# A change to a kernel

A Trainium2 kernel in Tile. Each change is traced through the code before it is run; then its result is given, and at the end why.

## The inputs

From the reference program:

~~~python
D_MODEL = 1024
BATCH = 1
SEQ = 1024
DEPTH = 1
N_META = 16
GLA_WIDTH = D_MODEL // 2
GLA_HEADS = 4
GLA_DV = GLA_WIDTH // GLA_HEADS
GLA_DK = GLA_DV // 2
GLA_QK = GLA_HEADS * GLA_DK
GATE_RANK = 16
GATE_NORM = 16.0
CHUNK = 64
SUB = 16
CONV_CH = D_MODEL - GLA_WIDTH
CONV_K = 3
D_FF = 4 * D_MODEL
EPS = 1e-6
PROJ_SIZES = (GLA_QK, GLA_QK, GLA_WIDTH, GLA_WIDTH, GATE_RANK, CONV_CH, CONV_CH, CONV_CH)
PROJ_WIDTH = 2 * GLA_QK + 2 * GLA_WIDTH + GATE_RANK + 3 * CONV_CH
_first_inputs = first_inputs
_narrow_inputs = first_inputs
HEAD_DIM = 64
W_FOX = (D_MODEL * 3 // 8) // HEAD_DIM * HEAD_DIM
N_HEADS_FOX = W_FOX // HEAD_DIM
CONV_CH_2 = D_MODEL // 4
W_DIL = D_MODEL - W_FOX - CONV_CH_2
N_HEADS_DIL = W_DIL // HEAD_DIM
DILATION_PAIRS = ((128, 1), (512, 4), (2048, 16))
CONV_K_2 = 31
FFN_CONV_K = 3
D_FF_2 = ((8 * D_MODEL // 3 + 127) // 128) * 128
Q_BLOCK = 128
OFF_QA = 0
OFF_KA = OFF_QA + W_FOX
OFF_VA = OFF_KA + W_FOX
OFF_FA = OFF_VA + W_FOX
def setup_inputs(seed=0):
    out = dict(first_inputs(seed))
    for name, value in second_inputs(seed + 1).items():
        if name != "x":
            out[name + "_2"] = value
    for name, value in third_inputs(seed + 2).items():
        if name != "x":
            out[name + "_3"] = value
    return out
def setup_inputs(seed=0):
    import zlib
    import numpy as np
    out = dict(_drawn_inputs(seed))
    spreads = {}
    factors = {'norm1_pre_3': 3.638, 'norm1_post_3': 3.91, 'b_pool_3': 3.636}
    for name, (base, spread) in spreads.items():
        noise = np.random.default_rng([zlib.crc32(name.encode()), seed]).standard_normal(out[name].shape)
        drawn = base * np.exp(spread * noise) if base else spread * noise
        out[name] = jnp.asarray(drawn.astype(out[name].dtype))
    for name, factor in factors.items():
        out[name] = (out[name] * factor).astype(out[name].dtype)
    return out
~~~

## The kernel

This version passes the check below. Parts that the changes do not touch are left out, as marked.

~~~python
from contextlib import ExitStack
import numpy as np
import concourse.bass as bass
import concourse.tile as tile
from concourse import mybir
F32 = mybir.dt.float32
F32R = mybir.dt.float32r
BF16 = mybir.dt.bfloat16
U8 = mybir.dt.uint8
AF = mybir.ActivationFunctionType
ALU = mybir.AluOpType
PSUM = bass.MemoryType.PSUM
DRAM = bass.MemoryType.DRAM
P = 128
D = 1024
T = 1024
KT = 8
NM = 16
EPS = 1e-6
NEG = -1e30
# ... lines 21 to 37 left out
def _cols(w):
    k, n = w.shape
    return np.ascontiguousarray(w.reshape(k // P, P, n // P, P).transpose(2, 1, 0, 3))
def _pairs(w):
    n = w.shape[1]
    return np.ascontiguousarray(w.reshape(4, 2, P, n).transpose(0, 2, 1, 3))
def _feat(a):
    return np.ascontiguousarray(a.T.reshape(KT, P, a.shape[0]).transpose(1, 0, 2))
def lay_out(i):
# ... lines 47 to 49 left out
    sm = np.zeros((P, NS), np.float32)
# ... lines 51 to 54 left out
    q, k, v, g, gr, cb, cc, cx = np.split(w, np.cumsum([256, 256, 512, 512, 16, 512, 512]), axis=1)
    a["w1_v"] = _pairs(np.concatenate([v, gr], 1))
    a["w1_qk"] = np.concatenate([_cols(k), _cols(q)])
    a["w1_g"] = _cols(g)
    a["w1_c"] = np.ascontiguousarray(
        np.stack([_cols(cc), _cols(cx), _cols(cb)], 1).reshape(12, P, KT, P))
# ... lines 61 to 65 left out
    o = np.cumsum([384, 384, 384, 6, 384, 384, 384, 256])
    qa, ka, va, fa, qb, kb, vb, gv, gg = np.split(w, o, axis=1)
    a["w2_g"] = np.ascontiguousarray(np.stack([_cols(gv), _cols(gg)], 1).reshape(4, P, KT, P))
    a["w2_va"] = _pairs(np.concatenate([va, fa], 1))
    a["w2_vb"] = _pairs(vb)
    a["w2_qk"] = np.ascontiguousarray(np.concatenate([
        np.stack([_cols(qa), _cols(ka)], 1).reshape(6, P, KT, P),
        np.stack([_cols(qb), _cols(kb)], 1).reshape(6, P, KT, P)]))
# ... lines 74 to 76 left out
    a["w2_up"] = np.ascontiguousarray(np.stack([up[:22], up[22:]], 1).reshape(44, P, KT, P))
# ... lines 78 to 81 left out
    a["w3_u"] = np.concatenate([_cols(w[:, 1024:]), _cols(w[:, :512])])
    a["wsp"] = np.ascontiguousarray(i["w_spatial_3"].transpose(2, 0, 1))
    a["bsp"] = i["b_spatial_3"].reshape(1, 512)
    a["lnv"] = np.stack([i["ln_v_gain_3"], i["ln_v_bias_3"]])
    a["w_pool"] = np.ascontiguousarray(i["w_pool_3"].transpose(1, 0, 2))
    a["w3_out"] = _cols(i["w_out_3"])
    a["w3_up"] = _cols(i["w_fc1_3"])
    a["w3_down"] = i["w_fc2_3"].reshape(32, P, D)
    a["ident"] = np.eye(P, dtype=np.float32)
    r = np.arange(P)
    j, q_ = r[:, None], r[None, :]
    lv = [(j // (2 * m) == q_ // (2 * m)) & (j // m % 2 == 0) & (q_ // m % 2 == 1)
          for m in (32, 16, 8, 4, 2, 1)] + [j == q_]
    a["lvl"] = np.stack(lv, 1).astype(np.float32)
    a["tril"] = (j <= q_).astype(np.float32)
    def count(d):
        return sum(((d >= 0) & (d <= w) & (d % s == 0)).astype(np.float32)
# ... lines 99 to 106 stand in the diff
    a["rcnt"] = rc
    return a
class Unit:
    def __init__(self, ap, n, phase, kind="w", col=0):
        self.ap, self.n, self.phase, self.kind, self.col = ap, n, phase, kind, col
        self.hi = self.lo = self.raw = self.pool = self.grp = None
class Group:
    pass
class Stream:
    def __init__(self, k):
        self.k = k
        self.seq = []
        self.nd = self.ns = 0
        self.free = {"A": 4, "B": 0}
# ... lines 121 to 134 left out
    def load(self):
        u = self.seq[self.nd]
        u.at = -100.0
        if u.ap is not None:
            u.raw = self.raw()
            self.k.nc.sync.dma_start(out=u.raw[:, :u.n], in_=u.ap)
            u.at = self.k.pe
        self.nd += 1
    def ready(self, u):
        if u.kind == "ada":
            return self.k.ada_room()
        if u.kind == "g":
            return self.groom[u.col[0]]
# ... lines 148 to 151 left out
        elif self.free["A"]:
# ... lines 153 to 156 left out
    def _split(self):
# ... lines 158 to 167 left out
        elif u.kind == "g":
            j, i = u.col
            k.split(k.Hh[:, 4 * j + i, :T], k.Hl[:, 4 * j + i, :T], u.raw[:, :T])
        elif u.kind == "r":
            g.r1 = u.raw
        else:
# ... lines 174 to 181 left out
            elif u.kind == "b":
# ... lines 183 to 186 left out
            elif u.kind == "c":
                k.tt(g.r2[:, L], g.r2[:, L], g.r1[:, L], ALU.add)
                src = g.r2
            elif u.kind == "d":
# ... lines 191 to 198 left out
    def tick(self):
        self.k.ada_flush()
        if self.ns < self.nd and self.k.pe - self.seq[self.ns].at > self.LEAD:
# ... lines 202 to 212 left out
class Kern:
# ... lines 214 to 222 left out
    def col(self, name, j=0):
# ... lines 224 to 227 left out
    def pool(self, name, bufs=1, space=None, side="left"):
        es = ExitStack()
        kw = {"side": side} if space is None else {"space": space}
        if space is PSUM:
            kw["side"] = side
        p = es.enter_context(self.tc.tile_pool(name=name, bufs=bufs, **kw))
        self.stacks.append(es)
        return p, es
    def count(self, eng, out, fixed, per):
        self.clk[eng] = max(self.clk[eng], self.pe) + fixed + per * out.free_size()
    def after(self, extra):
        return -max(max(self.clk.values()), self.pe) - extra
    def tt(self, out, a, b, op, eng=None):
        eng = eng or self.nc.vector
        eng.tensor_tensor(out=out, in0=a, in1=b, op=op)
        self.count(eng, out, 0.06, 1.05e-3 if eng is self.nc.vector else 2.3e-3)
    def stt(self, out, a, s, b, op0, op1):
        self.count(self.nc.vector, out, 0.06, 1.15e-3)
        self.nc.vector.scalar_tensor_tensor(out=out, in0=a, scalar=s, in1=b, op0=op0, op1=op1)
    def ts(self, out, a, s1, s2, op0, op1, eng=None):
        self.count(eng or self.nc.vector, out, 0.06, 0.6e-3 if eng is None else 1.2e-3)
        (eng or self.nc.vector).tensor_scalar(out=out, in0=a, scalar1=s1, scalar2=s2, op0=op0, op1=op1)
    def act(self, out, in_, f, bias=0.0, scale=1.0, **kw):
        self.count(self.nc.scalar, out, 0.1, 0.83e-3)
        if f == AF.Copy:
            self.nc.scalar.activation(out, in_, f, scale=scale, **kw)
        else:
            self.nc.scalar.activation(out, in_, f, bias=bias, scale=scale, **kw)
    def mm(self, out, l, r, s, e, grp=False):
        self.nc.tensor.matmul(out, l, r, start=s, stop=e, skip_group_check=grp)
        self.pe += r.free_size() * (4 if r.dtype == F32 else 1) / 2400.0
    def dma(self, out, in_):
        self.nc.sync.dma_start(out=out, in_=in_)
    def spill(self, dst, src):
        self.dma(dst, src.bitcast(F32))
    def load_r(self, dst, src):
        self.dma(dst.bitcast(F32), src)
    def split(self, hi, lo, src, eng=None):
        self.act(hi, src, AF.Copy)
# ... lines 267 to 269 left out
        return self.mmps[-1].tile([P, 512], F32, tag="mm", name="mm")
# ... lines 271 to 284 left out
    def free(self, t):
        self.held = {p: x for p, x in self.held.items() if x is not t}
    def flex(self, mm=0, ax=0, **other):
# ... lines 288 to 292 left out
        for n, k in dict(mm=mm, **other).items():
# ... lines 294 to 304 left out
    def bg(self, gen):
        self.bgs.append(gen)
        self.due[gen] = 0.0
        return gen
    def fine(self, timed=True, force=()):
        for g in list(self.bgs):
            d = self.due[g]
            if (d is None and timed) or (d is not None and self.pe < d and g not in force):
                continue
            while True:
                r = next(g, self)
                if r is self:
# ... lines 317 to 319 left out
                if r is not None:
                    r = -r if r < 0 else max(d or 0.0, self.pe - 1.5) + r
                d = self.due[g] = r
                if d is None or d > self.pe:
# ... lines 324 to 326 left out
    def wait(self, *gens):
        n = 0
        while any(g in self.bgs for g in gens) if gens else self.bgs:
            n += 1
            self.fine(False, gens if gens and n % 20 else list(self.bgs))
            if not gens:
                self.W.tick()
    def drain(self):
        self.wait()
    def mm3(self, ps, whi, wlo, xhi, xlo, first, last, grp=False):
# ... lines 337 to 339 left out
    def fm(self, u, ps, c0, c1, ks=range(KT), first=True, last=True):
        n = len(ks)
        for i, k in enumerate(ks):
            if i == 4:
                self.step()
            elif i % 2 == 0 and i:
# ... lines 346 to 349 left out
    def tm(self, us, w, t0, t1, pieces, steps=(4,)):
        for k in range(KT):
            if k in steps:
                self.step()
            elif k % 2 == 0 and k:
                self.fine()
            u, o = self.W.get(us[k // 2]), (k % 2) * w
            hh, hl = self.Hh[:, k, t0:t1], self.Hl[:, k, t0:t1]
            for ps, c0, c1 in pieces:
                self.mm(ps, hh, u.hi[:, o + c0:o + c1], k == 0, False)
                self.mm(ps, hh, u.lo[:, o + c0:o + c1], False, False)
# ... lines 361 to 364 left out
        for i, (c0, c1) in enumerate(chunks):
# ... lines 366 to 373 left out
    def run_(self, gen):
        for _ in gen:
# ... lines 376 to 392 left out
    def row_bcast(self, r, ps, nt=4, p=P, w=P):
        for i in range(nt):
            self.mm(ps[:, i * w:(i + 1) * w], r[:w, i:i + 1].to_broadcast([w, P]), self.ident[:w, :w],
                    True, True)
    def var_rstd(self, ps, nt, dim, p=P):
# ... lines 398 to 413 left out
    def sq_add(self, acc, x, i, o=0, scale=1.0, eng=None):
        n = x.shape[-1]
        if i == 0 or i == KT - 1:
            d = o + 512 * (i > 0)
            self.act(acc[:, d:d + n], x, AF.Square, scale=scale)
        else:
            t = self.tp.tile([P, 512], F32, tag="t", name="sq")[:, :n]
            self.act(t, x, AF.Square, scale=scale)
# ... lines 422 to 425 left out
    def norm_apply(self, part, rows, g, shift=None, keep=False):
        half, c0, c1 = part
        n, o = c1 - c0, c0 - half * 512
        pool = self.nc.gpsimd
        def rest(k, t):
            hi, lo = self.Hh[:, k, c0:c1], self.Hl[:, k, c0:c1]
            if keep:
                if shift is not None:
# ... lines 434 to 436 left out
            elif shift is None:
                self.split(hi, lo, t, pool if k % 2 else None)
            elif k % 2:
# ... lines 440 to 445 left out
        for k in range(KT):
            x = self.X[half][:, k, o:o + n]
            t = x if keep else self.tp.tile([P, 512], F32, tag="t", name="nt")[:, :n]
# ... lines 449 to 455 left out
        half, c0, c1 = part
        n = c1 - c0
        yield self.after(first)
        ps = self.ax()
# ... lines 460 to 467 left out
        half, c0, c1 = part
        n, o = c1 - c0, c0 - half * 512
        yield self.after(2.0)
        ps = self.ax()
# ... lines 472 to 483 left out
    def keep_x(self, half):
        c = half * 512
        for k in (0, 4):
            self.dma(self.xd[:, k:k + 4, c:c + 512], self.X[half][:, k:k + 4])
    def load_x(self, a=None):
        for half in (0, 1):
            c = half * 512
            for k in (0, 4):
                self.dma(self.X[half][:, k:k + 4], (self.xd if a is None else a)[:, k:k + 4, c:c + 512])
    def scale_x(self, half, g1, first=0.0):
# ... lines 494 to 496 left out
        for k in range(KT):
            x = self.X[half][:, k]
# ... lines 499 to 501 left out
    def ada_room(self):
        return self.adap is not None and len(self.ada_pend) < 3
    def ada_unit(self, u):
        m = u.col
# ... lines 506 to 513 left out
    def ada_flush(self, wait=8.0):
        while self.ada_pend and self.pe >= self.ada_pend[0][2] + wait:
            m, acc, _ = self.ada_pend.pop(0)
            ps = self.ax()
            self.mm(ps[:, 0:1], acc, self.ones[:, 0:1], True, True)
            self.tt(self.mod[:, m:m + 1], ps[:, 0:1], self.col("b_ada_3", m), ALU.add)
# ... lines 520 to 522 left out
    def setup(self):
        nc = self.nc
        self.cst, _ = self.pool("cst")
        self.sm = self.cst.tile([P, NS], F32, name="smalls")
        self.ident = self.cst.tile([P, P], F32, name="ident")
# ... lines 528 to 534 left out
        self.smp, _ = self.pool("smp", 2)
        self.W = Stream(self)
        self.W.raws = [self.pool("raw%d" % i)[0] for i in (0, 1)]
        self.W.pools["A"], _ = self.pool("ringA", 4)
        self.Hp, _ = self.pool("Hp")
        self.Hh = self.Hp.tile([P, KT, T + NM], F32R, name="Hh")
        self.Hl = self.Hp.tile([P, KT, T + NM], F32R, name="Hl")
        self.drp, _ = self.pool("drp", 1, DRAM)
        self.mm2, _ = self.pool("mm2", 2, PSUM)
# ... lines 544 to 559 left out
        def ada(n):
            for _ in range(n):
                if self.na < 48:
                    W.add(a["w_ada"][self.na].rearrange("p a b -> p (a b)"), D, "ada", kind="ada",
                          col=self.na)
# ... lines 565 to 614 left out
    def open_x(self):
        xp, e1 = self.pool("xp", 1, None, "right")
        self.X = [xp.tile([P, KT, 512], F32, name="X%d" % h) for h in (0, 1)]
        self.tp, e2 = self.pool("tpx", 3, None, "right")
# ... lines 619 to 655 left out
    def proj(self, us, evac, tail, ks=range(KT), cut=0, need=None, limit=2):
# ... lines 657 to 670 left out
        for i, (m, c0, c1) in enumerate(order):
# ... lines 672 to 692 left out
    def ready(self, part):
        self.wait(*(self.norms[c // 256] for c in range(part[1], part[2], 256)))
# ... lines 695 to 714 left out
        for _, x, hi, lo in sorted(todo, key=lambda e: e[0]):
            self.split(hi, lo, x)
            yield 1.5
    def part7(self, u, o, piece, ps, first, last=True):
# ... lines 719 to 726 left out
    def up7(self, name):
# ... lines 728 to 736 left out
        def relu2(dst, src, m, t, scale=1.0):
# ... lines 738 to 745 left out
        def scratch():
            return self.tp.tile([P, 512], F32, tag="t", name="st")
# ... lines 748 to 767 left out
        self.wait(*self.norms.values())
        self.wait(pieces)
# ... lines 770 to 858 left out
    def down7(self, name, add, tail, quarters=False):
# ... lines 860 to 942 left out
        ps = self.ax()
# ... lines 944 to 959 left out
    def block1(self):
        nc, W, S, a = self.nc, self.W, self.S, self.a
        v = nc.vector
        self.flex(mm=2, ax=2)
# ... lines 964 to 1016 left out
        for t in range(9):
# ... lines 1018 to 1026 left out
            self.act(V[:n, t, :264], p0[:n, :264], AF.Copy)
# ... lines 1028 to 1036 left out
        def gates():
            lf = g1.tile([P, 7, P], F32, name="lf")
            self.dma(lf, a["lvl"])
# ... lines 1040 to 1046 left out
            for g in range(3):
                pt = self.ax()
                for t in range(4 * g, min(4 * g + 4, 9)):
                    n = P if t < 8 else NM
                    o = (t - 4 * g) * P
                    nc.tensor.transpose(pt[:NM, o:o + n], grt[:n, t], self.ident[:n, :n])
                n = 512 if g < 2 else NM
                self.act(grT[:, g * 512:g * 512 + n], pt[:NM, :n], AF.Copy)
                yield
            yield
            for j in range(2):
                for c0, c1 in self.CH3:
                    pz = self.ax()[:, :c1 - c0]
                    self.mm(pz, wg[:, j * P:(j + 1) * P], grT[:, c0:c1], True, True)
                    self.act(zt[:, j, c0:c1], pz, AF.Identity, bias=self.col("b_gate", j))
# ... lines 1062 to 1069 left out
            self.act(dec[:, :, 0:16, None], bl, AF.Exp)
            self.act(dec[:, :, 16:17], b[:, :, T + NM - 1:T + NM], AF.Exp)
            v.tensor_copy(lvl, lf)
        self.bg(gates())
        for j in range(2):
            self.run_(self.feat(S["qk1"][j], self.CH3,
                                lambda ps, c0, c1: self.act(kk[:, j, c0:c1], ps, AF.Copy)))
        for j in range(2):
            self.run_(self.feat(S["qk1"][2 + j], self.CH2,
                                lambda ps, c0, c1: self.act(q[:, j, c0:c1], ps, AF.Copy, scale=0.125)))
# ... lines 1080 to 1083 left out
        self.tp, tp_es = self.pool("tp1", 2)
# ... lines 1085 to 1087 left out
        self.bg(gla)
# ... lines 1089 to 1092 left out
        yd = [self.drp.tile([3, P, T], F32, name="yc%d" % i) for i in range(2)]
        for m in range(4):
            cct = cp.tile([P, T + NM], F32, tag="cc", name="cct")
            yt = cp.tile([P, T], F32, tag="yt", name="yt")
            cw = [self.col("conv_w", t * 4 + m) for t in range(3)]
            self.run_(self.feat(S["c1"][3 * m], self.CH3,
                                lambda ps, c0, c1: self.act(cct[:, c0:c1], ps, AF.Copy)))
# ... lines 1100 to 1102 left out
            self.act(yt, u[:, :T], AF.Copy, scale=cw[2])
# ... lines 1104 to 1107 left out
            def ev(ps, c0, c1):
                self.tt(yt[:, c0:c1], yt[:, c0:c1], ps, ALU.mult)
                if m == 3:
                    self.split(self.Hh[:, 7, c0:c1], self.Hl[:, 7, c0:c1], yt[:, c0:c1])
                    for j in range(3):
                        self.load_r(self.Hh[:, 4 + j, c0:c1], yd[0][j, :, c0:c1])
                        self.load_r(self.Hl[:, 4 + j, c0:c1], yd[1][j, :, c0:c1])
# ... lines 1115 to 1127 left out
        self.flex(mm=2, ax=2)
# ... lines 1129 to 1142 left out
    def gla(self, V, q, kk, b, sg, dec, lvl):
        nc = self.nc
        gw = self.gw
        kd = gw.tile([P, 2, NM], F32, tag="kdm", name="kdm", bufs=1)
        self.tt(kd, b[:, :, T + NM - 1:].to_broadcast([P, 2, NM]), b[:, :, T:], ALU.subtract)
        self.act(kd, kd, AF.Exp)
# ... lines 1149 to 1152 left out
        for p in range(2):
            nc.tensor.transpose(pt[:NM, p * P:(p + 1) * P], kd[:, p], self.ident)
        kdT = gw.tile([NM, 256], F32, tag="kdTm", name="kdTm", bufs=1)
        self.act(kdT, pt[:NM, :256], AF.Copy)
# ... lines 1157 to 1161 left out
        hs = gw.tile([P, 2, P], F32, tag="hs", name="hs", bufs=5)
# ... lines 1163 to 1169 left out
        def elem(gi, m):
            sl = slice(gi * 256, gi * 256 + 256)
            f = gw.tile([P, 2, 256], F32, tag="f", name="f", bufs=3)
            bl, br = half4(b[:, :, sl], m)
            fl, fr = half4(f, m)
            kl, _ = half4(kk[:, :, sl], m)
            _, qr = half4(q[:, :, sl], m)
            r = bl[:, :, :, m - 1:m].to_broadcast([P, 2, 128 // m, m])
            self.tt(fl, r, bl, ALU.subtract, nc.gpsimd)
            self.tt(fr, br, r, ALU.subtract, nc.gpsimd)
            self.act(f, f, AF.Exp)
# ... lines 1181 to 1188 left out
        def norm(po, vs, so, gi):
            for par in range(2):
                sq = self.tp.tile([P, 512], F32, tag="t", name="sq")
# ... lines 1192 to 1198 left out
            for par in range(2):
                pb = self.ax()
                self.row_bcast(r[:, 4 * par:4 * par + 4], pb)
                self.stt(so[par], so[par], self.col("gla_norm_w"), pb.rearrange("p (a b) -> p a b", b=256),
# ... lines 1203 to 1205 left out
        for gi in range(4):
# ... lines 1207 to 1213 left out
            def pairs(l, lh, rh):
                pa = [self.ap_.tile([P, 2, 2, P], F32, tag="pa", name="pa") for _ in range(2)]
# ... lines 1216 to 1226 left out
            qe = gw.tile([P, 2, 256], F32, tag="qe", name="qe", bufs=1)
            ke = gw.tile([P, 2, 256], F32, tag="ke", name="ke", bufs=1)
            self.act(qe, bg_, AF.Exp)
# ... lines 1230 to 1233 left out
            self.act(ke, ke, AF.Exp)
# ... lines 1235 to 1241 left out
            for i in range(2):
                pt = self.ax()
                for p in range(2):
                    nc.tensor.transpose(pt[:, p * P:(p + 1) * P], ke[:, p, i * P:(i + 1) * P], self.ident)
                kT = gw.tile([P, 256], F32, tag="kT", name="kT", bufs=1)
                self.act(kT, pt[:, :256], AF.Copy)
# ... lines 1248 to 1251 left out
                for c in range(2):
# ... lines 1253 to 1258 left out
                    hn = gw.tile([P, 2, P], F32, tag="hs", name="hs", bufs=5)
# ... lines 1260 to 1274 left out
            po = [self.ap_.tile([P, 2, 2, P], F32, tag="pa", name="po") for _ in range(2)]
# ... lines 1276 to 1290 left out
            self.bg(norm(po, vs, [sv[:, par, :, sl] for par in range(2)], gi))
            yield
    def block2(self):
        nc, W, S, a = self.nc, self.W, self.S, self.a
        v = nc.vector
        dr = self.drp
        qd = [dr.tile([6, P, T], F32, name="qd%d" % i) for i in range(4)]
        vd = [dr.tile([6, P, 8, P], F32, name="vd%d" % i) for i in range(2)]
        augA = dr.tile([6, 6, T], F32, name="augA")
        augB = dr.tile([6, 4, T], F32, name="augB")
        yd = [dr.tile([2, P, T], F32, name="yd%d" % i) for i in range(2)]
        yf = dr.tile([3, P, T], F32, name="yf")
        self.flex(mm=2, ax=2)
        if self.ffn_es:
            self.close_ffn()
        self.tp, tp_es = self.pool("tp2", 2)
# ... lines 1307 to 1316 left out
        def conv():
            for m in range(2):
                while done[0] <= m:
                    yield
                w = [self.col("conv_w_2", t * 2 + m) for t in range(31)]
                def mul(t, o):
                    self.act(o, yc[m][:, t:t + T], AF.Copy, scale=w[t])
                self.ts(ca[m], yc[m][:, 0:T], w[0], self.col("conv_b_2", m), ALU.mult, ALU.add)
# ... lines 1325 to 1327 left out
                for i, t in enumerate(range(1 + NP, 31)):
                    self.stt(ca[m], yc[m][:, t:t + T], w[t], ca[m], ALU.mult, ALU.add)
                    if todo and (NP - 1 - len(todo)) * nd <= i * (NP - 1):
                        s = cp.tile([P, T], F32, tag="s", name="cs", bufs=2)
# ... lines 1332 to 1338 left out
            for _ in range(5):
                yield
            for c0, c1 in self.CH2:
# ... lines 1342 to 1344 left out
                mu = self.tp.tile([P, 512], F32, tag="t", name="mu")
                self.act(mu, pm, AF.Copy, scale=1.0 / 256)
                ss = cp.tile([P, T], F32, tag="s", name="css", bufs=2)
# ... lines 1348 to 1360 left out
                for m in range(2):
                    x = ca[m][:, c0:c1]
                    self.stt(x, x, self.col("cnorm_g_2", m), pb, ALU.mult, ALU.mult)
                    self.act(x, x, AF.Silu, bias=self.col("cnorm_b_2", m))
# ... lines 1365 to 1370 left out
        self.bg(conv())
        for m in range(2):
            v.memset(yc[m][:, 0:30], 0.0)
        for half, (c0, c1) in enumerate(self.CH2):
            for j in range(4):
# ... lines 1376 to 1381 left out
                if j % 2 == 0:
                    self.act(y, ps, AF.Copy)
                else:
                    t = self.tp.tile([P, 512], F32, tag="t", name="sgm")
# ... lines 1386 to 1391 left out
            if not half and 1 in self.norms:
                self.wait(self.norms[1])
        self.close_x()
        def values(us, width, br):
            us = [W.get(u) for u in us]
            for t_ in range(8):
# ... lines 1398 to 1403 left out
                self.act(vst[:, :, 64:128], p3, AF.Copy)
                self.tt(vst[:, :, 0:64], p3, vst[:, :, 64:128].bitcast(F32), ALU.subtract)
                self.spill(vd[br][:, :, t_].rearrange("h p c -> p h c"), vst)
# ... lines 1407 to 1411 left out
        def qk(u, i, scale, dst):
            def ev(ps, c0, c1):
                hi, lo = hilo()
                self.act(hi, ps, AF.Copy, scale=scale)
                self.stt(lo, ps, scale, hi.bitcast(F32), ALU.mult, ALU.subtract)
                self.spill(qd[dst][i, :, c0:c1], hi)
                self.spill(qd[dst + 1][i, :, c0:c1], lo)
# ... lines 1419 to 1423 left out
        def forget():
# ... lines 1425 to 1430 left out
            self.dma(bf, a["b_forget"])
            v.memset(on.bitcast(F32), 1.0)
            yield
            for hf in range(2):
                pt = self.ax()
                for i in range(4):
                    nc.tensor.transpose(pt[:6, i * P:(i + 1) * P], zf[:, hf * 4 + i], self.ident)
# ... lines 1438 to 1442 left out
            self.act(h[2], cr, AF.Copy, scale=-1.0)
            self.stt(h[3], cr, -1.0, h[2].bitcast(F32), ALU.mult, ALU.subtract)
            for j in range(2):
                self.spill(augB[:, j], h[j])
                self.spill(augA[:, 2 + j], h[2 + j])
            for j in (2, 3):
                self.spill(augB[:, j], on)
            for j in (0, 1, 4, 5):
                self.spill(augA[:, j], on)
        self.open_ring("b2")
        self.run_(values(S["va2"], 390, 0))
        W.bphase = ()
        self.bg(forget())
        self.run_(pair(0))
        self.close_ffn()
        self.run_(pair(1))
        self.run_(pair(2))
        W.tick()
        self.drain()
        for e in (fp_es, cp_es):
            e.close()
        self.flex(ax=2, op_=1)
        def dense():
            yield from values(S["vb2"], 384, 1)
# ... lines 1467 to 1488 stand in the diff
                    t = self.tp.tile([P, 512], F32, tag="t", name="fi")
                    self.dma(t, yf[f, :, c0:c1])
                    yield 6.0
                    self.split(self.Hh[:, f, c0:c1], self.Hl[:, f, c0:c1], t)
        dg = dense()
        nd = 0
        i = 0
        self.fox_done = False
        for light in self.attention(at):
            i += light
            while nd < min(i * 0.21, 20):
                next(dg, None)
                nd += 1
            if nd == 20 and self.fox_done:
                nd += 1
                self.run_(dg)
                for m in range(2):
                    self.load_r(self.Hh[:, 6 + m, :T], yd[0][m])
                    self.load_r(self.Hl[:, 6 + m, :T], yd[1][m])
                self.bg(fox_in())
# ... lines 1509 to 1512 left out
        self.flex(mm=2, ax=2)
# ... lines 1514 to 1536 left out
        while half not in self.branches or self.branches[half] in self.bgs:
            self.fine(False, list(self.bgs))
    def attention(self, at):
        nc = self.nc
        sk, ep, yp = at["sk"], at["ep"], at["yp"]
        LAG = 4
        def load(h):
            br, hh = divmod(h, 6)
            pr, o = (h // 2), 64 * (h % 2)
            A1 = sk.tile([P, T], F32R, tag="A1", name="A1")
            A2 = sk.tile([70, T], F32R, tag="A2", name="A2")
            B1 = sk.tile([P, T], F32R, tag="B1", name="B1")
            B2 = sk.tile([70, T], F32R, tag="B2", name="B2")
            qh, ql, kh, kl = (t[pr, o:o + 64] for t in at["qd"])
            self.load_r(B1[0:64], qh)
            self.load_r(B1[64:128], qh)
            self.load_r(A1[0:64], kh)
            self.load_r(A1[64:128], kl)
            self.load_r(A2[0:64], kh)
            self.load_r(B2[0:64], ql)
            if br == 0:
# ... lines 1558 to 1564 stand in the diff
            nc.vector.memset(t[:, :, 128:VW].bitcast(F32), 1.0)
        def load_v(c):
            c["V"] = V[c["h"] % 2]
            self.load_r(c["V"][:, :, 0:P], at["vd"][c["br"]][c["h"] % 6])
        def scores(c, j):
            if j < 4:
                qt, c0, n = j, 0, (j + 1) * P
# ... lines 1572 to 1608 stand in the diff
            if kt < 4:
                ST += [(kt, kt * P, 512 - kt * P), (kt, 512, 512)]
            else:
# ... lines 1612 to 1633 stand in the diff
            e = c["e"].pop(0)
            ph = ep.tile([P, 512], F32R, tag="ph", name="ph", bufs=LAG)[:, :n]
            pl = ep.tile([P, 512], F32R, tag="pl", name="pl", bufs=LAG)[:, :n]
            self.split(ph, pl, e)
            c["p"].append((ph, pl))
        def pv(c, j):
            kt, q0, n = ST[j]
            ph, pl = c["p"].pop(0)
            if j == 0:
                c["O"] = [self.op_.tile([P, 512], F32, tag="o%d" % i, name="o%d" % i) for i in (0, 1)]
            half = q0 // 512
            o = c["O"][half][:, q0 % 512:q0 % 512 + n]
            v = c["V"]
            self.mm(o[0:66], v[:, kt, 64:VW], ph, kt == 0, False)
            self.mm(o[0:64], v[:, kt, 0:64], ph, False, False)
            self.mm(o[0:66], v[:, kt, 64:VW], pl, False, kt == 4 * half + 3)
        def finish(c, half):
            br, hh = divmod(c["h"], 6)
            if hh == 0 and half == 0:
                if br:
                    self.wait_branch(0)
                    self.wait_branch(1)
                    self.branches = {}
                    self.fox_done = True
                self.yT = yp.tile([P, 3, T], F32, tag="yT", name="yT")
            o = c["O"][half]
            y = self.yT
            p = hh % 2 * 64
            r = 64 * (1 - half) + p // 2
            self.act(rows[r:r + 1], o[64:65], AF.Copy)
            self.act(y[p:p + 64, hh // 2, half * 512:half * 512 + 512], o[0:64], AF.Copy)
            if p:
                self.bg(divide(y, br, hh // 2, half))
        def divide(y, br, t, half):
            yield self.after(0.5)
            ps = self.ax()
            b = 64 * (1 - half)
            for i in range(4):
                self.mm(ps[:, 2 * i:2 * i + 2], rows[b:b + 33, i * P:(i + 1) * P],
                        self.ident[b:b + 33, b:b + 33:32], True, True)
            r = yp.tile([P, 4, 2], F32, tag="rd", name="rd", bufs=2)
            nc.vector.reciprocal(out=r.rearrange("p a b -> p (a b)"), in_=ps[:, 0:8])
            rb = self.tp.tile([P, 512], F32, tag="t", name="rb")
            nc.vector.tensor_copy(rb.rearrange("p (a b) -> p a b", b=64),
                                  r.rearrange("p a (b o) -> p (a b) o", o=1).to_broadcast([P, 8, 64]))
            yield self.after(1.5)
            pb = self.ax()
            for i in range(4):
                self.mm(pb[:, i * P:(i + 1) * P], rb[:, i * P:(i + 1) * P], self.ident, True, True)
            yh = y[:, t, half * 512:half * 512 + 512]
            self.tt(yh, yh, pb, ALU.mult)
            if t == 2:
                self.branches[half] = branch(br, y, half)
                self.bg(self.branches[half])
        def branch(br, y, half):
            c = slice(half * 512, half * 512 + 512)
            s = self.tp.tile([P, 512], F32, tag="t", name="bs")
            self.act(s, y[:, 0, c], AF.Square)
            for f in (1, 2):
                t = self.tp.tile([P, 512], F32, tag="t", name="bt")
# ... lines 1694 to 1696 left out
            ps = self.ax()
            self.col_sums(ps, s)
            r = self.var_rstd(ps[:, :4], 4, 384)
            yield self.after(2.0)
            pb = self.ax()
            self.row_bcast(r, pb)
            for f in range(3):
                x = y[:, f, c]
                self.stt(x, x, self.col("g_out_dil_2" if br else "g_out_fox_2", f), pb, ALU.mult, ALU.mult)
                if br:
                    self.split(self.Hh[:, 3 + f, c], self.Hl[:, 3 + f, c], x)
                else:
                    self.dma(at["yf"][f, :, c], x)
        rows = yp.tile([P, 512], F32, name="rows")
# ... lines 1711 to 1720 stand in the diff
            yield True
        yield True
        maxima(cur)
        yield True
        yield True
        for h in range(12):
            cur["p"], cur["e"] = [], []
            nx2 = None
            for j in range(14):
                if nxt and 3 <= j < 9:
                    scores(nxt, 2 * j - 6)
                    scores(nxt, 2 * j - 5)
                if nxt and j == 11:
                    maxima(nxt)
# ... lines 1735 to 1756 left out
    def block3(self):
        nc, W, S, a = self.nc, self.W, self.S, self.a
        v, gp = nc.vector, nc.gpsimd
        self.flex(mm=2, ax=2)
        if self.ffn_es:
            self.close_ffn()
        self.tp, tp_es = self.pool("tp3", 3)
# ... lines 1764 to 1772 left out
        def consts():
            self.dma(ws, a["wsp"])
            self.dma(tril, a["tril"])
            self.dma(bsp.rearrange("p a b -> p (a b)"), a["bsp"].partition_broadcast(P))
            for j in range(2):
                self.dma(lnv[:, j], a["lnv"][j:j + 1].partition_broadcast(P))
# ... lines 1779 to 1797 left out
        for t in range(8):
            if t == 4 and 1 in self.norms:
                self.wait(self.norms[1])
# ... lines 1801 to 1810 left out
            if t % 4 == 3:
                self.bg(norm_v(t // 4))
# ... lines 1813 to 1822 left out
        self.dma(wpl, a["w_pool"])
        self.dma(rcn, a["rcnt"])
        def pools():
            for g in range(4):
# ... lines 1827 to 1841 left out
                for c0, c1 in self.CH2:
                    ps = self.ax()
                    self.mm(ps, wpl[:, g], dst[:, c0:c1], True, True)
                    self.ts(z[:, c0:c1], ps, self.col("b_pool_3", g), self.col("pool_scale_3", g),
                            ALU.add, ALU.mult)
                yield
        def spatial():
            for h in range(4):
                for g, (c0, c1) in enumerate(self.CH2):
# ... lines 1851 to 1856 left out
                    t = self.tp.tile([P, 512], F32, tag="t", name="sgt")
# ... lines 1858 to 1867 left out
        self.bg(pl)
        for j in range(4):
            self.run_(self.feat(S["u3"][j], self.CH2,
                                lambda ps, c0, c1: self.act(zb[:, j, c0:c1], ps, AF.Copy)))
            ready[0] = j + 1
        sp = spatial()
        self.bg(sp)
        def ev(ps, c0, c1):
            self.act(u_[:, j, c0:c1], ps, AF.Gelu_apprx_tanh)
            if j == 3:
                self.wait(pl)
# ... lines 1879 to 1885 left out
        ks = (4, 5, 6, 7, 0, 1, 2, 3)
# ... lines 1887 to 1891 left out
        def evac(m, part, ps, i):
            half, c0, c1 = part
            o = c0 - half * 512
            if not M:
                self.wait(sp)
# ... lines 1897 to 1904 left out
                sx.extend(self.bg(self.scale_x(h, self.xg, 14.0 + 12.0 * h)) for h in (0, 1))
# ... lines 1906 to 1908 left out
            self.act(x, ps, AF.Copy)
            self.sq_add(acc[half], x, i, o)
        def post(part):
# ... lines 1912 to 1917 left out
            self.wait(sx[half])
# ... lines 1919 to 1923 left out
            for k in range(KT + 2):
# ... lines 1925 to 1927 left out
                if 1 <= k <= KT:
                    x = self.X[half][:, k - 1, o:o + n]
                    self.tt(x, x, M[half][:, k - 1, o:o + n], ALU.add, gp if k % 2 else None)
                if k >= 2:
                    x = self.X[half][:, k - 2, o:o + n]
# ... lines 1933 to 1938 left out
        self.proj(S["o3"], evac, post, ks, 7, need, 4)
# ... lines 1940 to 1944 left out
        def add(m, part, ps, first, last):
            half, c0, c1 = part
            o = c0 - half * 512
            x = self.X[half][:, m, o:o + c1 - c0]
            if first:
                self.act(x, ps, AF.Copy)
# ... lines 1951 to 1959 left out
        def take_slots():
            ts = []
            for q in "AB":
                while W.free[q] and len(ts) < 8:
                    W.free[q] -= 1
                    for n in ("hi", "lo"):
# ... lines 1966 to 1968 left out
                        self.dma(t, self.xd[:, k:k + 2, 0:512])
                        ts.extend((t[:, 0], t[:, 1]))
            xr.append(ts)
        def tail(part):
# ... lines 1973 to 1975 left out
            if half and len(xr) < 2:
                t = self.hp.tile([P, KT, 512], F32, tag="h0", name="xr")
                self.dma(t, self.xd[:, :, 512:])
# ... lines 1979 to 1986 left out
            for k in range(KT + 1):
                if k < KT:
                    f = self.X[half][:, k, o:o + n]
                    self.stt(f, f, self.gp[:, k:k + 1], pb[:, :n], ALU.mult, ALU.mult)
                if k:
                    f = self.X[half][:, k - 1, o:o + n]
                    x = xr[half][k - 1]
                    self.tt(f, f, x[:, o:o + n], ALU.add, gp if not half or k % 2 else None)
                    self.dma(self.out[:, k - 1, c0:c1], f)
# ... lines 1996 to 2008 left out
def kernel(**inputs):
    import concourse.bacc as bacc
    from concourse.bass_utils import run_bass_kernel_spmd
    arrays = {"in_" + n: np.ascontiguousarray(x)
              for n, x in lay_out({n: np.asarray(v) for n, v in inputs.items()}).items()}
# ... lines 2014 to 2021 left out
    return np.ascontiguousarray(y.transpose(2, 1, 0)).reshape(1, T, D)
~~~

## The check

Each version is built for the chip and then run in the instruction-level simulator with its race detector on. The run must end, and the outputs must be finite and agree with the reference within bounds. A version can fail by a data race, a semaphore race, a deadlock, NaN or inf, wrong values, a read of memory that it has not written, or a refusal by the build. The simulator fills memory that was never written with NaN and refuses most reads of bytes that still belong to an earlier tile. Tile gives a tile its slot at its first write; tiles of one tag take their slots in the order in which the code first writes them, while other ready work may be reordered; a deadlock over slots is found when the kernel is built. The race detector takes semaphore waits and drains, with what follows from them, as order. Queue order serves between TensorE's matmuls and transposes, except in the row-tile case below; on another engine it does not order a compute instruction's write after an earlier compute instruction's read, whatever the distance. It also counts as data races, when nothing orders them, two engines on one PSUM bank and 32-partition quadrant, reads included; two matmuls from different row tiles of one tiling mode into one bank and quadrant; and two Pool instructions in which different Q7 cores both read or both write the same 16 partitions, the cores being counted from each operand's start partition. A wait on an engine's compute instruction covers its earlier compute instructions. Most reads of SBUF or PSUM bytes last written under another tensor's name are refused, padding included.

## Change 1, to the kernel above

~~~diff
--- before.py
+++ after.py
@@ -99,8 +99,11 @@
                    for w, s in ((128, 1), (512, 4), (2048, 16)))
     c = np.arange(1024)[None, :]
     cs, ct = count(r[:, None] - c + 896), count(c - r[:, None])
-    a["dil"] = np.stack([np.where(cs > 0, 0, NEG), np.where(ct > 0, 0, NEG), ct], 1).astype(np.float32)
-    a["fox"] = np.stack([np.where(q_ <= j, 0, NEG), np.where(j <= q_, 0, NEG)], 1).astype(np.float32)
+    a["dil"] = np.stack([np.where(n > 0, np.log(np.maximum(n, 1.0)), NEG) for n in (cs, ct)],
+                        1).astype(np.float32)
+    past = np.zeros((P, 384))
+    a["fox"] = np.concatenate([past, np.where(q_ <= j, 0, NEG), np.where(j <= q_, 0, NEG)],
+                              1).astype(np.float32)
     rc = np.zeros((P, 4, 16), np.float32)
     for g_, w_ in enumerate((2, 4, 8, 16)):
         rc[:, g_] = 1.0 / np.minimum(np.arange(16) + 1.0, w_)
@@ -1467,22 +1470,12 @@
             for i in (3, 4, 5):
                 yield from pair(i)
         tb, tb_es = self.pool("tbl")
-        identb = tb.tile([P, P], BF16, name="identb")
-        v.tensor_copy(identb, self.ident)
-        fox = tb.tile([P, 2, P], BF16, name="fox")
-        dil = tb.tile([P, 3, T], BF16, name="dil")
+        fox = tb.tile([P, 640], BF16, name="fox")
+        dil = tb.tile([P, 2, T], F32, name="dil")
         yp, yp_es = self.pool("yp")
-        t = self.tp.tile([P, 512], F32, tag="t", name="tf")[:, 0:256].rearrange("p (a b) -> p a b", b=P)
-        self.dma(t, a["fox"])
-        v.tensor_copy(fox, t)
-        t = yp.tile([P, 3, T], F32, tag="yT", name="tf")
-        self.dma(t, a["dil"])
-        for j in range(3):
-            self.act(dil[:, j], t[:, j], AF.Copy)
         sk, sk_es = self.pool("sk", 2)
         ep, ep_es = self.pool("ep", 2)
-        at = dict(qd=qd, vd=vd, augA=augA, augB=augB, yf=yf, identb=identb, fox=fox, dil=dil, sk=sk,
-                  ep=ep, yp=yp)
+        at = dict(qd=qd, vd=vd, augA=augA, augB=augB, yf=yf, fox=fox, dil=dil, sk=sk, ep=ep, yp=yp)
         def fox_in():
             for c0, c1 in self.CH2:
                 for f in range(3):
@@ -1558,7 +1551,10 @@
                 self.load_r(A2[64:70], at["augA"][hh])
                 self.load_r(B2[64:68], at["augB"][hh])
             else:
+                nc.gpsimd.memset(B2[64:68].bitcast(F32), 0.0)
                 self.load_r(A2[64:66], at["augA"][0, 0:2])
+                self.load_r(A2[66:68], at["augA"][0, 0:2])
+                self.load_r(A2[68:70], at["augA"][0, 0:2])
             return dict(h=h, br=br, A1=A1, A2=A2, B1=B1, B2=B2)
         V = [sk.tile([P, 8, VW], F32R, name="V%d" % i, bufs=1) for i in (0, 1)]
         for t in V:
@@ -1572,37 +1568,43 @@
             else:
                 qt, ch = 4 + (j - 4) // 2, (j - 4) % 2
                 c0, n = (0, 512) if ch == 0 else (512, (qt - 3) * P)
-            br = c["br"]
-            kq = 68 if br == 0 else 64
             ps = self.ax()[:, :n]
             qs, ks = slice(qt * P, qt * P + P), slice(c0, c0 + n)
             self.mm(ps, c["B1"][:, qs], c["A1"][:, ks], True, False)
-            diag = c0 + n == (qt + 1) * P
-            self.mm(ps, c["B2"][:kq, qs], c["A2"][:kq, ks], False, br == 0 and not diag)
-            if br == 1:
+            self.mm(ps, c["B2"][:68, qs], c["A2"][:68, ks], False, True)
+            mask = None
+            if c["br"] == 1:
                 o = 896 - qt * P + c0
-                self.mm(ps, at["identb"], at["dil"][:, 0, o:o + n], False, True)
-            elif diag:
-                self.mm(ps[:, n - P:], at["identb"], at["fox"][:, 0], False, True)
+                mask = at["dil"][:, 0, o:o + n]
+            elif c0 + n == (qt + 1) * P:
+                mask = at["fox"][:, 512 - n:512]
             if j == 0:
                 c["mx"] = ep.tile([P, 16], F32, tag="mx", name="mx")
             col = qt if c0 == 0 else 8 + qt
-            nc.vector.tensor_reduce(out=c["mx"][:, col:col + 1], in_=ps, axis=mybir.AxisListType.X,
-                                    op=ALU.max)
+            mx = c["mx"][:, col:col + 1]
+            if mask is None:
+                nc.vector.tensor_reduce(out=mx, in_=ps, axis=mybir.AxisListType.X, op=ALU.max)
+            else:
+                nc.vector.tensor_tensor_reduce(out=ps, in0=ps, in1=mask, scale=1.0, scalar=NEG,
+                                               op0=ALU.add, op1=ALU.max, accum_out=mx)
+            self.count(nc.vector, ps, 0.06, 1.05e-3)
             if j == 11:
                 mx = c["mx"]
                 self.tt(mx[:, 4:8], mx[:, 4:8], mx[:, 12:16], ALU.max)
         def maxima(c):
             mx = c["mx"]
+            if c["h"] == 6:
+                dbg = self.drp.tile([P, 16], F32, name="dbgmx")
+                self.dma(dbg, mx)
+                self.dbge = self.drp.tile([12, P, 512], F32, name="dbge")
             pt = self.ax()
             nc.tensor.transpose(pt[:8, :P], mx[:, 0:8], self.ident)
-            mh = ep.tile([8, P], F32R, tag="mh", name="mh")
-            ml = ep.tile([8, P], F32R, tag="ml", name="ml")
+            mh = ep.tile([8, P], F32R, tag="mh", name="mh", bufs=1)
+            ml = ep.tile([8, P], F32R, tag="ml", name="ml", bufs=1)
             self.act(mh, pt[:8, :P], AF.Copy, scale=-1.0)
             self.stt(ml, pt[:8, :P], -1.0, mh.bitcast(F32), ALU.mult, ALU.subtract)
-            o = 68 if c["br"] == 0 else 64
-            for r, t in ((0, mh), (1, ml)):
-                self.dma(c["B2"][o + r:o + r + 1, :].rearrange("o (a b) -> o a b", b=P).bitcast(F32),
+            for r, t in ((68, mh), (69, ml)):
+                self.dma(c["B2"][r:r + 1, :].rearrange("o (a b) -> o a b", b=P).bitcast(F32),
                          t.bitcast(F32))
         ST = []
         for kt in range(8):
@@ -1612,22 +1614,21 @@
                 ST.append((kt, kt * P, T - kt * P))
         def probs(c, j):
             kt, q0, n = ST[j]
-            br = c["br"]
-            kq = 70 if br == 0 else 66
             ps = self.ax()[:, :n]
             ks, qs = slice(kt * P, kt * P + P), slice(q0, q0 + n)
-            diag = q0 == kt * P
             self.mm(ps, c["A1"][:, ks], c["B1"][:, qs], True, False)
-            self.mm(ps, c["A2"][:kq, ks], c["B2"][:kq, qs], False, br == 0 and not diag)
+            self.mm(ps, c["A2"][:, ks], c["B2"][:, qs], False, True)
             o = q0 - kt * P
-            if br == 1:
-                self.mm(ps, at["identb"], at["dil"][:, 1, o:o + n], False, True)
-            elif diag:
-                self.mm(ps[:, :P], at["identb"], at["fox"][:, 1], False, True)
             e = ep.tile([P, 512], F32, tag="e", name="e", bufs=3)[:, :n]
-            self.act(e, ps, AF.Exp)
-            if br == 1:
-                self.tt(e, e, at["dil"][:, 2, o:o + n], ALU.mult)
+            if c["br"] == 1:
+                self.tt(e, ps, at["dil"][:, 1, o:o + n], ALU.add)
+                self.act(e, e, AF.Exp)
+            else:
+                if o == 0:
+                    self.tt(ps[:, :P], ps[:, :P], at["fox"][:, 512:], ALU.add)
+                self.act(e, ps, AF.Exp)
+            if c["h"] == 6:
+                self.dma(self.dbge[j, :, :n], e)
             c["e"].append(e)
         def probs2(c, j):
             n = ST[j][2]
@@ -1711,10 +1712,17 @@
         nc.vector.memset(rows, 0.0)
         self.branches = {}
         cur = load(0)
+        tf = [self.tp.tile([P, 512], F32, tag="t", name="tf") for _ in (0, 1)]
+        self.dma(tf[0], self.a["fox"][:, :512])
+        self.dma(tf[1][:, :P], self.a["fox"][:, 512:])
         load_v(cur)
         nxt = load(1)
+        self.dma(at["dil"], self.a["dil"])
         prev = None
-        for _ in range(12):
+        for i in range(12):
+            if i == 6:
+                nc.vector.tensor_copy(at["fox"][:, :512], tf[0])
+                nc.vector.tensor_copy(at["fox"][:, 512:], tf[1][:, :P])
             yield True
         for j in range(12):
             scores(cur, j)
~~~

### Trace

1. Hunks, in diff order.
- `lay_out`: `a["dil"]` becomes [128, 2, 1024] of log counts or NEG; `a["fox"]` becomes [128, 640].
- `block2`: `identb` goes; `fox` is [P, 640] BF16 and `dil` [P, 2, T] F32 in pool `tbl`; the loads of both tables move into `attention`.
- `load`, branch 1: Pool memset of `B2[64:68]`, and three DMAs into `A2[64:70]`.
- `scores`: the mask matmuls go; a VectorE `tensor_tensor_reduce` is done in place on PSUM, with `accum_out` in `mx`.
- `maxima`: for head 6, a DMA of the whole `mx` to a DRAM tile `dbgmx`, and a DRAM tile `dbge`; `mh` and `ml` get bufs=1; the rows become 68 and 69.
- `probs`: K=70 always; masks are added by VectorE; for head 6, `e` is dumped.
- Start of `attention`: two `tf` tiles of tag `t`, the table DMAs, and copies at i == 6.

2. Tables. `past` is 384 columns, plus 128, plus 128, which makes 640. For a fox diagonal in scores, `fox[:, 512 - n:512]` with n=128 is columns 384:512, the `q_ <= j` mask; with n=512 it is 0:512, that is 384 zeros and then the mask on the last 128 columns. In probs, `fox[:, 512:]` is the `j <= q_` mask. For the dilated branch, j=0 gives o=896, n=128, ending at 1024. For qt=7, ch=1: c0=512, n=512, o=512, ending at 1024. For qt=4, ch=0: o=384, n=512, ending at 896. All are in range. Multiplying by the count after Exp and adding its log before Exp agree, and NEG stays finite, so Exp yields 0. The values hold.

3. The extra rows for the dilated branch. Are rows 64 to 69 all written before use? `augA[0, 0:2]` is ones, by `for j in (0, 1, 4, 5): self.spill(augA[:, j], on)`. `A2[64:66]`, `A2[66:68]` and `A2[68:70]` therefore hold ones. `B2[64:68]` is zero from `nc.gpsimd.memset(B2[64:68].bitcast(F32), 0.0)`, SBUF only, which Pool may write. `scores` uses 68 rows, adding 0·1. `maxima` writes rows 68 and 69 before `probs` takes all 70, and adds −max there. Closed by these lines.

4. VectorE operand legality. `out=ps, in0=ps, in1=mask` has one PSUM input and one SBUF input. The Trainium skill's PSUM page allows at most one tensor input from PSUM and wants 4-byte writes; `ps` is F32. `self.tt(ps[:, :P], ps[:, :P], at["fox"][:, 512:], ALU.add)` is the same case. All start at partition 0. `accum_out` is an F32 [P, 1] in SBUF. The builder's own handling of these keywords is not on the page. Nothing printed forbids the operation.

5. The `t` slots. `tp2` has 2 buffers, and both are taken by `tf[0]` and `tf[1]`. Does a later `t` tile wait for ever? The release follows the two copies at i == 6, which need only two DMAs and the `fox` tile. A `t` tile asked for by a background generator between i=0 and 6 would wait for copies that depend on nothing of its own. Tile may place those ready copies first, so no cycle follows. The copies come before the first `scores(cur, j)`, after the 12 yields. `dil` is loaded by DMA before any head-6 use, and a DMA F32 to F32 casts nothing.

6. `mh`, `ml` at bufs=1: each is written by ScalarE or VectorE and read by one DMA. The next head's writer waits for that DMA's release. No other holder exists, so this only serialises.

7. Space. `tbl` went from 256 + 512 + 6144 = 6912 bytes to 1280 + 8192 = 9472, so 2560 more. `mh` and `ml` each lose one 512-byte buffer, 1024 fewer. The net is about 1.5 KiB; the total cannot be formed from the printed lines.

8. The dump in `maxima`: `self.dma(dbg, mx)` reads all 16 columns of `mx`. Which columns are written? `col = qt if c0 == 0 else 8 + qt`.
- j=0..3: qt=j, c0=0, columns 0, 1, 2, 3.
- j=4: qt=4, ch=0, column 4; j=5: ch=1, c0=512, column 12.
- j=6, 7: columns 5 and 13; j=8, 9: columns 6 and 14.
- j=10, 11: columns 7 and 15.
- At j=11, `self.tt(mx[:, 4:8], mx[:, 4:8], mx[:, 12:16], ALU.max)` writes 4:8 again.

Columns 8, 9, 10 and 11 have no writer, for any head. The tile is `ep.tile([P, 16], F32, tag="mx", name="mx")`, with no memset. Earlier heads in the same slots also left columns 8 to 11 alone.

9. Was that range read before? The unchanged lines read `mx[:, 0:8]` in the transpose and 4:8 with 12:16 in the `tt`. Neither touches 8:12, so the hole was harmless until now. The new DMA reads bytes 32 to 47 of each partition's tile. `ep` is opened late in block 2, after `xp`, `fp_es`, `cp_es`, the block 1 pools and others have closed, so the bytes either were last written under another tile's name, which is refused, or were never written and hold NaN. Both are the same missing write.

10. Is the dump reached? `c["h"] == 6` holds when `maxima(nxt)` runs with `nxt` for head 6, in the trip for h=5 at j == 11. All heads 0 to 11 run, so this is certain on every schedule.

11. The remaining dump. `self.dma(self.dbge[j, :, :n], e)`: `ST` has 4·2 + 4 = 12 entries, which matches `[12, P, 512]`. `e` is fully written over n columns by Exp. `dbge` is made in `maxima` for head 6, before head 6's `probs`. Nothing reads either DRAM tile, so no order hangs on them. Sound.

12. PSUM hazards. The in-place writes follow the stop matmul and precede ScalarE's Exp through Tile's tracking of one tile; two live tiles do not share a bank. No fault there.

13. Weighing. The mask rewrite holds in values, shapes and operands. The debug DMA of `mx` reads four columns that nobody wrote, on every schedule. The forecast is a refusal for reading unwritten or stale bytes; a NaN carried into the dump is a lesser possibility, and lack of space a smaller one.

Verdict before the run: it reads memory that it has not written, or goes out of bounds (chance of passing: 6 in 100).

### Result

The version read memory that it had not written, or went out of bounds.

~~~text
RuntimeError: Attempt to read data for sbuf tensor mx_12456 (id: 1203) accessed memory that's potentially conflicting with
  - X0_3486 (line 620, 
~~~

## Trying a fix

Steps 8 to 10 found this fault: `mx_12456` is head 6's `mx`, read by `self.dma(dbg, mx)`. `X0_3486`, with line 620 for its allocation in `open_x`, owned the bytes earlier. The message is cut there. Dumping only the written columns keeps the dump honest.

~~~diff
--- before.py
+++ after.py
@@ -1596,5 +1596,6 @@
             if c["h"] == 6:
                 dbg = self.drp.tile([P, 16], F32, name="dbgmx")
-                self.dma(dbg, mx)
+                self.dma(dbg[:, 0:8], mx[:, 0:8])
+                self.dma(dbg[:, 12:16], mx[:, 12:16])
                 self.dbge = self.drp.tile([12, P, 512], F32, name="dbge")
             pt = self.ax()
~~~

Columns 0:8 and 12:16 are all written by `scores` before `maxima`, so both DMAs read only owned bytes; nothing reads `dbg`, so its gap at 8:12 is harmless. No tile grows. The run stopped at head 6's dump, so the dilated branch's values, the new rows 64 to 69 and the `dbge` dumps are still untried and could hide a second fault. By the code they hold, so a pass is likely. Chance of passing: 85 in 100.

The patched version gave wrong values.

~~~text
output 0 (1, 1024, 1024): relative error 1.052e-01 (under 2e-2 is asked for); farthest at (0, 567, 446): -93.59275817871094 for -2.538702964782715
~~~

### A second try, on top of the first

The first fault is gone; the values it hid now show. The likely source is `rows`. An odd head's `finish` queues `divide`, which reads `rows` only once resumed; the next head's `finish` overwrites row `64 * (1 - half)`. Row 567 lies in half 1. Scores cover 4608 columns per head, so PE now counts 7 * 4608 / 2400 = 13.4, down from 17.3 without the mask matmuls. The new `self.count(nc.vector, ps, 0.06, 1.05e-3)` adds 5.6 to dilated VectorE's 5.6 for `tt` and, likely, 5.6 in `split`: 16.7. `after` follows that growing clock, so by head 9 `divide` can be issued after head 10's write, and Tile orders it there. The repair must finish `divide` before its row is rewritten; a wait in `finish` does so whatever the clock estimates say.

~~~diff
--- before.py
+++ after.py
@@ -1663,8 +1663,10 @@
             p = hh % 2 * 64
             r = 64 * (1 - half) + p // 2
+            if not p and half in divs:
+                self.wait(divs[half])
             self.act(rows[r:r + 1], o[64:65], AF.Copy)
             self.act(y[p:p + 64, hh // 2, half * 512:half * 512 + 512], o[0:64], AF.Copy)
             if p:
-                self.bg(divide(y, br, hh // 2, half))
+                divs[half] = self.bg(divide(y, br, hh // 2, half))
         def divide(y, br, t, half):
             yield self.after(0.5)
@@ -1712,4 +1714,5 @@
         rows = yp.tile([P, 512], F32, name="rows")
         nc.vector.memset(rows, 0.0)
+        divs = {}
         self.branches = {}
         cur = load(0)
~~~

Each even head now completes the preceding pair's `divide` of the same half before writing `rows`, so its row sums belong to its own heads. `wait` forces a generator past its due time, as `wait_branch` already does, and no tile grows. The risks are an order of `t` or PSUM slots changed by the forced resume, and the clock backlog resting partly on left-out lines; another value fault would then remain. Chance of passing: 77 in 100.

The patched version passed the check.

The pass confirms that the first patch left a second fault and that a wait before `rows` is rewritten, with the first patch kept, is enough; not run on a chip. It cures both. The dumps stay, without the unwritten columns 8 to 11. The wait can force `divide` before its due time, giving up some of its deferral. The backlog estimate by head 9 is not proven: the 5.6 for `split` guessed at left-out lines.

## Why change 1 failed

Two faults stood in change 1. For the first, the check's rule decides: most reads of bytes last written under another tensor's name are refused, and this DMA's was. Before the change, only `mx[:, 0:8]` and `mx[:, 12:16]` were read, so the gap between them did no harm.

For the second, Tile keeps the order in which the code issues conflicting accesses to one tile. If a deferred generator issues its read after a later head's write, Tile faithfully orders the read after it and the divisor is wrong, with no race to report. Before the change, in the printed lines, nothing but the time estimates kept `divide` ahead of the rewrite of `rows`, except at head 6, where `wait_branch` comes first. The change removed PE time and counted more VectorE time; the added wait makes the order independent of both.

On a chip the first fault would likely copy stale numbers into `dbgmx`, which no printed line reads, so the output would not suffer by it. The second, being in the issue order itself, would likely give wrong divisors there too; not run.

The trace in hindsight. Steps 8 and 9 decided the first run, and its result settles step 9's alternative: the bytes belonged to `X0`, not to memory never written. The wrong values came from a place that no step examined. Step 1 leaves out the new `self.count(nc.vector, ps, 0.06, 1.05e-3)`, and no step asks whether `after` may now resume `divide` later than the next head's `finish`. Step 13 weighs the mask rewrite by values, shapes and operands alone.

Step 6 is false in one point: `mh` is also read on VectorE, by `self.stt(ml, pt[:8, :P], -1.0, mh.bitcast(F32), ALU.mult, ALU.subtract)`. The next writer waits for that read too, so the conclusion that this only serialises stands. In step 5, "after the 12 yields" fits the first `scores`, not the copies, which stand at `i == 6`.

Steps 4 and 7 rested on builder behaviour and a space total that the page does not print, and step 5 on the check's line that other ready work may be reordered. The patched version keeps the reduce, the tables and the `tf` tiles and passes, which settles all three for this kernel.

To carry over. When a debug dump or other new read takes a whole tile, list the columns that the index formula really writes; a gap that narrower reads never touched becomes a read of an earlier tile's bytes or of bytes never written. When a change alters work or its time estimate, check also that every deferred read of a reused buffer is issued before the next write.
